# A change to a kernel

A Trainium2 kernel in Tile for eight cores. Each change is traced through the code before it is run; then its result is given, and at the end why.

## The inputs

From the reference program:

~~~python
D_MODEL = 2048
BATCH = 1
SEQ = 256
DEPTH = 1
MIX_W = D_MODEL // 2
DIFF_HEADS = 8
DIFF_HEAD_DIM = MIX_W // DIFF_HEADS // 2
DIFF_V_DIM = 2 * DIFF_HEAD_DIM
CONV_CH = MIX_W
CONV_WIDTH = 31
RET_HEADS = 8
RET_HEAD_DIM = MIX_W // RET_HEADS
N_BRANCH = 3
XATTN_HEADS = 4
XATTN_HEAD_DIM = D_MODEL // XATTN_HEADS
MEM_TOKENS = 256
FFN_HIDDEN = -(-8 * D_MODEL // (3 * 256)) * 256
ROPE_THETA = 10000.0
Q_BLOCK = 128
RET_CHUNK = 128
EPS = 1e-6
NEG_INF = -1e30
IN_SPLITS = [MIX_W, MIX_W, MIX_W,
             2 * CONV_CH,
             MIX_W, MIX_W, MIX_W, MIX_W,
             N_BRANCH * D_MODEL]
IN_COLS = sum(IN_SPLITS)
kernel_name = "hybrid_diffattn_conformer_retention_block"
_drawn_inputs = setup_float32
def setup_float32(seed: int = 0) -> dict:
    key = jax.random.key(0)
    ks = jax.random.split(key, 24)
    f32 = jnp.float32
    def nrm(k, shape, fan_in):
        return jax.random.normal(k, shape, f32) * fan_in ** -0.5
    def gain(k, shape):
        return 1.0 + 0.02 * jax.random.normal(k, shape, f32)
    return {
        "x": jax.random.normal(ks[0], (BATCH, SEQ, D_MODEL), f32),
        "mem": jax.random.normal(ks[1], (BATCH, MEM_TOKENS, D_MODEL), f32),
        "norm_mix": gain(ks[2], (DEPTH, D_MODEL)),
        "w_in": nrm(ks[3], (DEPTH, D_MODEL, IN_COLS), D_MODEL),
        "diff_lambda": 0.1 * jax.random.normal(ks[4], (DEPTH, 4, DIFF_HEAD_DIM), f32),
        "diff_subln": gain(ks[5], (DEPTH, DIFF_V_DIM)),
        "conv_w": nrm(ks[6], (DEPTH, CONV_WIDTH, CONV_CH), CONV_WIDTH),
        "conv_b": 0.02 * jax.random.normal(ks[7], (DEPTH, CONV_CH), f32),
        "conv_ln_g": gain(ks[8], (DEPTH, CONV_CH)),
        "conv_ln_b": 0.02 * jax.random.normal(ks[9], (DEPTH, CONV_CH), f32),
        "ret_gn_g": gain(ks[10], (DEPTH, MIX_W)),
        "w_branch": nrm(ks[11], (DEPTH, N_BRANCH, MIX_W, D_MODEL), MIX_W),
        "w_out": nrm(ks[12], (DEPTH, D_MODEL, D_MODEL), D_MODEL),
        "norm_xattn": gain(ks[13], (DEPTH, D_MODEL)),
        "norm_mem": gain(ks[14], (DEPTH, D_MODEL)),
        "xattn_wq": nrm(ks[15], (DEPTH, D_MODEL, D_MODEL), D_MODEL),
        "xattn_wkv": nrm(ks[16], (DEPTH, D_MODEL, 2 * D_MODEL), D_MODEL),
        "xattn_wo": nrm(ks[17], (DEPTH, D_MODEL, D_MODEL), D_MODEL),
        "norm_ffn": gain(ks[18], (DEPTH, D_MODEL)),
        "ffn_w13": nrm(ks[19], (DEPTH, D_MODEL, 2 * FFN_HIDDEN), D_MODEL),
        "ffn_w2": nrm(ks[20], (DEPTH, FFN_HIDDEN, D_MODEL), FFN_HIDDEN),
        "norm_final": gain(ks[21], (D_MODEL,)),
    }
def setup_float32(seed=0):
    import zlib
    import numpy as np
    out = dict(_drawn_inputs(seed))
    spreads = {}
    factors = {'norm_mix': 2.689,
     'diff_lambda': 8.0,
     'diff_subln': 5.912,
     'conv_b': 4.267,
     'conv_ln_g': 8.0,
     'conv_ln_b': 8.0,
     'ret_gn_g': 8.0,
     'norm_xattn': 8.0,
     'norm_mem': 8.0,
     'norm_ffn': 12.021,
     'norm_final': 7.615}
    for name, (base, spread) in spreads.items():
        noise = np.random.default_rng([zlib.crc32(name.encode()), seed]).standard_normal(out[name].shape)
        drawn = base * np.exp(spread * noise) if base else spread * noise
        out[name] = __import__('jax').numpy.asarray(drawn.astype(out[name].dtype))
    for name, factor in factors.items():
        out[name] = (out[name] * factor).astype(out[name].dtype)
    return out
def setup_inputs():
    return {k: jnp.asarray(v).astype(jnp.bfloat16) for k, v in setup_float32(0).items()}
~~~

## The kernel

This version passes the check below. Parts that the changes do not touch are left out, as marked.

~~~python
import math
import numpy as np
import ml_dtypes
import concourse.bass as bass
import concourse.tile as tile
from concourse import mybir
from concourse.replica_groups import get_cc_xor_peer_info
BF = mybir.dt.bfloat16
HF = mybir.dt.float16
F32 = mybir.dt.float32
ALU = mybir.AluOpType
ACTF = mybir.ActivationFunctionType
AX = mybir.AxisListType
# ... lines 14 to 16 left out
HID = 704
# ... lines 18 to 32 left out
def _tables():
    def bf(a):
        return np.asarray(a, np.float32).astype(ml_dtypes.bfloat16)
    ident = np.eye(128, dtype=np.float32)
# ... lines 37 to 44 left out
    mask = np.where(np.arange(128)[None, :] <= np.arange(128)[:, None], 0.0, -1e30)
# ... lines 46 to 59 left out
    dec = np.zeros((8, 128, 256), np.float64)
# ... lines 61 to 65 left out
def kernel(tc, ins, outs):
# ... lines 67 to 73 left out
    pid = nc.sync.partition_id()
# ... lines 75 to 81 left out
    with ExitStack() as st:
# ... lines 83 to 86 left out
            def tile(shape, dtype, name):
                if name in OFF:
                    return BIG.tile(shape, dtype, name=name, offset=OFF[name])
                return P_.tile(shape, dtype, name=name)
        st.enter_context(tc.manual_schedule(engines={mybir.EngineType.PE, mybir.EngineType.Pool, mybir.EngineType.DVE, mybir.EngineType.Activation}))
        WK = st.enter_context(tc.tile_pool(name="wk", bufs=2))
        nhalf = P.tile([128, 4], F32, name="nhalf")
        nc.gpsimd.memset(nhalf[:], -0.5)
        def rsq(dst, src):
            nc.gpsimd.tensor_tensor(dst, src, nhalf[0:src.shape[0], 0:src.shape[1]], op=ALU.pow)
        PS = st.enter_context(tc.tile_pool(name="ps", bufs=1, space=bass.MemoryType.PSUM))
        def psA(shape, name, dtype=F32):
            return PS.tile(shape, dtype, name=name, tag="A", bufs=4)
        def psB(shape, name, dtype=F32):
            return PS.tile(shape, dtype, name=name, tag="B", bufs=2)
        def psC(shape, name, dtype=F32):
# ... lines 103 to 110 stand in the diff
                    mybir.DependencyInfo(mybir.DependencyClass.Sync, mybir.DependencyReason.DATA),
                    reason="pace",
                )
            loads.append(d)
            return d
        xt = P.tile([128, 2, 2048], BF, name="xt")
        for t in range(2):
            load(xt[:, t, :], x[0, t * 128:(t + 1) * 128, :])
        ident = P.tile([128, 128], BF, name="ident")
        nc.scalar.dma_start(out=ident[:], in_=ident_d[:, :])
        gv = P.tile([32, 128], BF, name="gv")
        nc.scalar.dma_start(out=gv[0:16, :], in_=ins["norm_mix"][0, :].rearrange("(k p) -> k p", p=128))
        nc.scalar.dma_start(out=gv[16:32, :], in_=ins["norm_mem"][0, :].rearrange("(k p) -> k p", p=128))
        def colload(dst, col0, width, halves=2):
# ... lines 125 to 134 left out
        def gload(b):
            w_ = P.tile([128, 16, 256], BF, name=f"wg{b}")
# ... lines 137 to 141 left out
        nc.sync.dma_start(out=sv[31:32, :], in_=ins["conv_b"][:, :])
        nc.sync.dma_start(out=sv[32:33, :], in_=ins["conv_ln_g"][:, :])
        nc.sync.dma_start(out=sv[33:34, :], in_=ins["conv_ln_b"][:, :])
        nc.sync.dma_start(out=sv[34:35, :], in_=ins["ret_gn_g"][:, :])
        nc.sync.dma_start(out=sv[35:36, :], in_=ins["diff_subln"][:, :])
        nc.sync.dma_start(out=sv[36:38, :], in_=ins["norm_xattn"][0, :].rearrange("(k p) -> k p", p=128))
        nc.sync.dma_start(out=sv[38:40, :], in_=ins["norm_ffn"][0, :].rearrange("(k p) -> k p", p=128))
        packed = P.tile([128, 384], BF, name="packed")
        nc.sync.dma_start(out=packed[:], in_=packed_d[:, :])
        rotd, rotr, mask = packed[:, 0:128], packed[:, 128:256], packed[:, 256:384]
        wrq = P.tile([128, 16, 128], BF, name="wrq"); colload(wrq[:], 5120, 128)
        tabs = P.tile([128, 4, 256], HF, name="tabs")
        nc.sync.dma_start(out=tabs[:].rearrange("p a b -> p (a b)"), in_=trig_d[:, :])
# ... lines 155 to 160 stand in the diff
            for i, col in enumerate((7168, 8192, 2048)):
                load(wtk[:, hh * 8:hh * 8 + 8, i * 128:(i + 1) * 128],
# ... lines 163 to 173 stand in the diff
                self.ss = P.tile([128, 2], F32, name=f"{name}_ss")
                self.rc = P.tile([128, 2], F32, name=f"{name}_rc")
                self.s2 = P.tile([128, 2], F32, name=f"{name}_s2")
                self.junk = P.tile([128, 2048], BF, name=f"{name}_junk")
                self.out = P.tile([128, 2, 2048], HF, name=f"{name}n")
            def squares(self, t):
                src, junk = self.src, self.junk
                c = slice(t, t + 1)
                if t < self.dve_tiles:
                    nc.scalar.activation(junk[:, 0:1024], src[:, t, 0:1024], ACTF.Square, scale=2048 ** -0.5, accum_out=self.ss[:, c])
                    nc.vector.scalar_tensor_tensor(junk[:, 1024:2048], in0=src[:, t, 1024:2048], scalar=1.0 / 2048, in1=src[:, t, 1024:2048],
                                                   op0=ALU.mult, op1=ALU.mult, accum_out=self.s2[:, c])
                else:
                    nc.scalar.activation(junk[:], src[:, t, :], ACTF.Square, scale=2048 ** -0.5, accum_out=self.ss[:, c])
            def rstd(self, t):
                c = slice(t, t + 1)
                if t < self.dve_tiles:
                    nc.vector.tensor_scalar(self.rc[:, c], self.ss[:, c], self.s2[:, c], EPS, op0=ALU.add, op1=ALU.add)
                else:
                    nc.vector.tensor_scalar(self.rc[:, c], self.ss[:, c], EPS, None, op0=ALU.add)
                rsq(self.rc[:, c], self.rc[:, c])
            def scale(self, t):
                nc.vector.tensor_scalar(self.out[:, t, :], self.src[:, t, :], self.rc[:, t:t + 1], None, op0=ALU.mult)
        def rms_T(sT, sn, gsl, name, groups=range(4)):
            for g4 in groups:
                p = psA([128, 4, 256], f"{name}_tp{g4}", HF)
                for t in range(2):
                    for kk in range(4):
                        k = g4 * 4 + kk
                        nc.tensor.transpose(p[:, kk, t * 128:(t + 1) * 128], sn[:, t, k * 128:(k + 1) * 128], ident16[:])
                if g4 % 2 == 0:
                    nc.vector.tensor_tensor(
                        sT[:, g4 * 4:g4 * 4 + 4, :], p[:],
                        gcol[:, gsl + g4 * 4:gsl + g4 * 4 + 4].unsqueeze(2).broadcast_to([128, 4, 256]), op=ALU.mult)
                else:
                    for kk in range(4):
                        k = g4 * 4 + kk
                        nc.scalar.activation(sT[:, k, :], p[:, kk, :], ACTF.Copy, scale=gcol[:, gsl + k:gsl + k + 1])
        ident16 = P.tile([128, 128], HF, name="ident16")
# ... lines 213 to 229 stand in the diff
        nc.vector.tensor_copy(gcol[:], pt[:])
        xT = P.tile([128, 16, 256], HF, name="xT")
        rms_T(xT, xn, 0, "x")
        gload(2)
        def kload(dst, src, pieces=2):
            ks = 16 // pieces
            for hh in range(pieces):
                load(dst[:, hh * ks:(hh + 1) * ks, :],
                     src[hh * ks * 128:(hh + 1) * ks * 128, :].rearrange("(k p) c -> p k c", p=128))
        wb = P.tile([128, 3, 8, 256], BF, name="wb")
        for b in (1, 2, 0):
            load(wb[:, b], ins["w_branch"][0, b, :, :].rearrange("(k p) c -> p k c", p=128))
# ... lines 242 to 256 left out
        class Exchange:
# ... lines 258 to 260 left out
            def gather(self, i, dst, src):
                inc = self.cc.remote_dma_broadcast_einops(dst, src, remote_sem=self.cc.sems[i], repeat="R p f -> S p R f")
                self.cc.wait_inc(self.cc.sems[i], inc, acquire=[dst])
            def swap(self, i, dst, mine):
                for arm in tc.SwitchCoreId([mybir.EngineType.Pool], n=128):
                    par = arm.logical % 2
                    peer = get_cc_xor_peer_info(arm.logical, 1)
                    self.cc.remote_dma(dst[:, par], mine, remote_sem=self.cc.sems[i], pid=peer.peer_pid,
                                       routing_id=peer.peer_routing_id, dma_engine_mask=peer.peer_dma_mask)
                    self.cc.wait_inc(self.cc.sems[i], bin(peer.peer_dma_mask).count("1"), acquire=[dst[:, 1 - par]])
            def close(self):
                self.ctx.__exit__(None, None, None)
        def projT(w_, c0, name):
            p = psA([128, 256], name)
# ... lines 275 to 299 stand in the diff
        nc.vector.scalar_tensor_tensor(u[:, 30:286], in0=cth[:], scalar=1.0, in1=can[:], op0=ALU.add, op1=ALU.mult)
        gth = P.tile([128, 3, 2, 256], HF, name="gth")
        def gate(b, c):
            p = projT(wg[b], c * 128, f"pg{b}{c}")
            nc.scalar.activation(gth[:, b, c, :], p[:], ACTF.Tanh, scale=0.5)
        gate(0, 0)
        scol = P.tile([128, 40], F32, name="scol")
        pt2 = psC([128, 40], "pt_s", BF)
        nc.tensor.transpose(pt2[:], sv[:], ident[0:40, 0:40])
        nc.vector.tensor_copy(scol[:], pt2[:])
        lnh = P.tile([128, 2], F32, name="lnh")
        nc.vector.tensor_scalar_mul(lnh[:], scol[:, 32:34], 0.5)
        sub8 = P.tile([128, 1], F32, name="sub8")
        nc.vector.tensor_scalar_mul(sub8[:], scol[:, 35:36], 0.8)
        identf = P.tile([128, 128], F32, name="identf")
# ... lines 315 to 329 left out
        yc = P.tile([128, 256], F32, name="yc")
        nc.vector.tensor_scalar(yc[:], pconv[:], scol[:, 31:32], None, op0=ALU.add)
        ycb = WK.tile([128, 2, 256], HF, name="ycb", bufs=1)
        nc.scalar.activation(ycb[:, 0, :], pconv[:], ACTF.Identity, bias=scol[:, 31:32])
        nc.scalar.activation(ycb[:, 1, :], pconv[:], ACTF.Square, bias=scol[:, 31:32])
        rqT = rope_fin(prq, rqraw, rotr, 2, "rq")
        prk = projT(wrk, 0, "prk")
        rkraw = rope_raw(prk, "rk")
        pst = psB([128, 4], "pst")
# ... lines 339 to 341 left out
        nc.vector.tensor_copy(cst[:], pst[:])
        csta = P.tile([128, 8, 4], F32, name="csta")
# ... lines 344 to 349 stand in the diff
        ptk = []
        def tk_mm(t, hh):
            if hh == 0:
                ptk.append(psA([128, 384], f"ptk{t}"))
            for k in range(hh * 8, hh * 8 + 8):
                nc.tensor.matmul(ptk[t][:], lhsT=xT[:, k, t * 128:(t + 1) * 128], rhs=wtk[:, k, :], start=k == 0, stop=k == 15)
        def tk_fin(t):
            p = ptk[t]
            nc.vector.tensor_copy(rv[:, t, :], p[:, 0:128])
            nc.scalar.copy(dv[:, t, :], p[:, 256:384])
            th = WK.tile([128, 128], F32, name=f"rgth{t}", tag="rgth")
            nc.scalar.activation(th[:], p[:, 128:256], ACTF.Tanh, scale=0.5)
            nc.vector.scalar_tensor_tensor(rgs[:, t, :], in0=th[:], scalar=1.0, in1=p[:, 128:256], op0=ALU.add, op1=ALU.mult)
        yrT = P.tile([128, 256], HF, name="yrT")
        def ret_scores(t):
            sc = []
            for kb in range(t + 1):
                p = psB([128, 128], f"prs{t}{kb}")
                nc.tensor.matmul(p[:], lhsT=rkT[:, kb * 128:(kb + 1) * 128], rhs=rqT[:, t * 128:(t + 1) * 128], start=True, stop=True)
                s_ = WK.tile([128, 128], HF, name=f"rsc{t}{kb}", tag=f"rsc{kb}")
                d0 = 0 if kb == t else 128
                nc.vector.tensor_tensor(s_[:], p[:], dec[:, d0:d0 + 128], op=ALU.mult)
                sc.append(s_)
            return sc
# ... lines 374 to 385 left out
        def ret_norm(t, py, ba, rs):
            yn = WK.tile([128, 128], F32, name=f"ryn{t}", tag="ryn")
            nc.vector.tensor_scalar(yn[:], py[:], ba[:, 0:1], rs[:], op0=ALU.subtract, op1=ALU.mult)
            yb_ = WK.tile([128, 128], HF, name=f"ryb{t}", tag="ryb")
            nc.vector.scalar_tensor_tensor(yb_[:], in0=yn[:], scalar=0.5, in1=rgs[:, t, :], op0=ALU.mult, op1=ALU.mult)
            return yb_
        def ret_T(t, yb_):
            pT = psC([128, 128], f"pryT{t}", HF)
            nc.tensor.transpose(pT[:], yb_[:], ident16[:])
            nc.scalar.activation(yrT[:, t * 128:(t + 1) * 128], pT[:], ACTF.Copy, scale=scol[:, 34:35])
        gate(1, 0)
        rkT = rope_fin(prk, rkraw, rotr, 2, "rk")
        gate(1, 1)
        yall = P.tile([128, 3, 8, 256], HF, name="yall")
        kvs = P.tile([128, 4, 256], HF, name="kvs")
# ... lines 401 to 444 stand in the diff
        def diff_out(t, wT):
            py = psB([128, 128], f"pdy{t}")
            for kb in range(t + 1):
                nc.tensor.matmul(py[:], lhsT=wT[:, kb * 128:(kb + 1) * 128], rhs=dv[:, kb, :], start=kb == 0, stop=kb == t)
            jk = WK.tile([128, 128], F32, name=f"djk{t}", tag="djk")
            s2 = WK.tile([128, 1], F32, name=f"ds2{t}", tag="ds2")
            nc.scalar.activation(jk[:], py[:], ACTF.Square, accum_out=s2[:])
            nc.vector.tensor_scalar(s2[:], s2[:], 1.0 / 128, EPS, op0=ALU.mult, op1=ALU.add)
            rsq(s2[:], s2[:])
            return py, s2
        def diff_norm(t, py, s2):
            yn = WK.tile([128, 128], HF, name=f"dyn{t}", tag="dyn")
            nc.vector.tensor_scalar(yn[:], py[:], s2[:], None, op0=ALU.mult)
# ... lines 458 to 470 left out
        def kv_v(t):
            p = psA([128, 256], f"pv{t}")
            for k in range(16):
                nc.tensor.matmul(p[:], lhsT=mT[:, k, t * 128:(t + 1) * 128], rhs=wkv[:, k, 256:512], start=k == 0, stop=k == 15)
            nc.scalar.copy(kvs[:, 2 + t, :], p[:])
        mparts, pbr = {}, {}
        def branch(t, b):
            ts_ = slice(t * 128, (t + 1) * 128)
            p = psA([128, 2, 128], f"pbr{t}{b}")
            for c in range(2):
                for R in range(8):
                    nc.tensor.matmul(p[:, c, :], lhsT=wb[:, b, R, c * 128:(c + 1) * 128], rhs=yall[:, b, R, ts_], start=R == 0, stop=R == 7)
            pbr[t, b] = p
# ... lines 484 to 490 stand in the diff
                nc.vector.tensor_tensor(m[:], m[:], mparts[t, 1][:], op=ALU.add)
        def merge(t):
            mg = P.tile([128, 2, 128], HF, name=f"mgd{t}")
            nc.vector.tensor_tensor(mg[:], mparts[t, 2][:], mparts[t, 0][:], op=ALU.add)
            xm.gather(t, mga[t][:], mg[:].rearrange("p a b -> p (a b)"))
# ... lines 496 to 506 stand in the diff
        cm2 = WK.tile([128, 2], F32, name="cm2")
        nc.vector.tensor_tensor(cm2[:], csm[:, 0:2], csm[:, 0:2], op=ALU.mult)
# ... lines 509 to 554 stand in the diff
        wT0 = diff_T(0, dw0)
        d1 = diff_scores(1)
        mnorm.rstd(0)
        do0 = diff_out(0, wT0)
        mnorm.squares(1)
        branch(0, 1)
# ... lines 561 to 567 stand in the diff
        branch(0, 2)
        do1 = diff_out(1, wT1)
        diff_fin(0, yn0)
        finish(0, 2)
        yn1 = diff_norm(1, *do1)
# ... lines 573 to 608 stand in the diff
            for c in range(2):
                if c == 1 and mid:
                    mid()
                for k in range(16):
                    nc.tensor.matmul(p[:, c, :], lhsT=wout[:, k, c * 128:(c + 1) * 128], rhs=mga[:, k // 2, (k % 2) * 128:(k % 2 + 1) * 128], start=k == 0, stop=k == 15)
            x1 = P.tile([128, 2, 128], F32, name=f"x1{t}")
# ... lines 615 to 621 stand in the diff
            x1x.gather(t, x1a[t][:].bitcast(F32), pay[:].bitcast(F32))
        def q_mm(t, x1a):
            pq = psA([128, 4, 64], f"pq{t}")
            for d in range(4):
                for k in range(16):
                    nc.tensor.matmul(pq[:, d, :], lhsT=wq[:, k, d * 128:(d + 1) * 128],
                                     rhs=x1a[:, k // 2, bass.ds(par_pe * 64 + (k % 2) * 128, 64)], start=k == 0, stop=k == 15)
            qT = WK.tile([128, 4, 64], HF, name=f"qT{t}", tag="b", bufs=5)
            nc.scalar.copy(qT[:], pq[:])
            ss = WK.tile([128, 1], F32, name=f"xss{t}", tag="xss")
            nc.vector.tensor_reduce(ss[:], x1a[:, :, 256:258].bitcast(F32).rearrange("p r o -> p (r o)"), axis=AX.X, op=ALU.add)
            nc.vector.tensor_scalar(ss[:], ss[:], rc2[:, t:t + 1], rce[:, t:t + 1], op0=ALU.mult, op1=ALU.add)
            psel = psB([64, 1], f"psel{t}")
            nc.tensor.matmul(psel[:], lhsT=sel[:], rhs=ss[:], start=True, stop=True)
            sc = WK.tile([64, 1], F32, name=f"xsc{t}", tag="xsc")
# ... lines 637 to 660 stand in the diff
        def pv(t, wT):
            po = psB([128, 4, 64], f"pxo{t}")
            for d in range(4):
# ... lines 664 to 671 stand in the diff
                if c == 1 and mid:
                    mid()
                for k in range(16):
                    h, d = k // 4, k % 4
                    nc.tensor.matmul(p[:, c, :].rearrange("p (a b) -> p a b", a=2), lhsT=wo[:, k, c * 128:(c + 1) * 128],
                                     rhs=oa[:, 2 * h:2 * h + 2, d, :], start=k == 0, stop=k == 15)
            x2 = P.tile([128, 2, 128], F32, name=f"x2{t}")
            nc.vector.tensor_tensor(x2[:], p[:], x1[:], op=ALU.add)
            pay = P.tile([128, PW], BF, name=f"x2p{t}")
            nc.vector.memset(pay[:, 256:PW], 0.0)
# ... lines 682 to 689 stand in the diff
            nc.vector.tensor_tensor(lo[:], x2[:], hi[:], op=ALU.subtract)
            return x2a[t], hi, lo
        def ffn1(t, x2a, mid=None):
            ss = WK.tile([128, 1], F32, name=f"fss{t}", tag="fss")
            nc.vector.tensor_reduce(ss[:], x2a[:, :, 256:258].bitcast(F32).rearrange("p r o -> p (r o)"), axis=AX.X, op=ALU.add)
            r = WK.tile([128, 2], F32, name=f"fr{t}", tag="fr")
            nc.vector.tensor_scalar(ss[:], ss[:], 4.0 / 2048, 4 * EPS, op0=ALU.mult, op1=ALU.add)
            rsq(r[:, 0:1], ss[:])
            nc.vector.scalar_tensor_tensor(r[:, 1:2], in0=r[:, 0:1], scalar=2.0, in1=r[:, 0:1], op0=ALU.mult, op1=ALU.mult)
            act = P.tile([128, 768], BF, name=f"fact{t}")
            nc.vector.memset(act[:, HID:768], 0.0)
            for hh in range(2):
# ... lines 702 to 715 left out
        def act_send(t, act):
            aT = P.tile([128, 6, 128], BF, name=f"aT{t}")
            pT = psC([128, 6, 128], f"pfT{t}", BF)
# ... lines 719 to 721 left out
            nc.scalar.copy(aT[:, 3:6, :], pT[:, 3:6, :])
            ax.gather(t, aa[t][:].rearrange("p r a b -> p r (a b)"), aT[:].rearrange("p a b -> p (a b)"))
        def ffn2(t, aa, hi, lo, mid=None):
            p = psA([128, 256], f"pf2{t}")
            for i, v in enumerate((hi, lo)):
                for c in range(2):
                    nc.tensor.matmul(p[:, c * 128:(c + 1) * 128], lhsT=v[:, c, :], rhs=ident[:], start=i == 0 and c == 0, stop=False, skip_group_check=True)
# ... lines 729 to 731 left out
                for j in range(6):
                    nc.tensor.matmul(p[:], lhsT=aa[:, R, j, :], rhs=w2[:, R, j, :], start=False, stop=(R == 7 and j == 5), skip_group_check=True)
# ... lines 734 to 740 stand in the diff
            nc.vector.tensor_reduce(ss[:], fa[t][:, :, 256:258].bitcast(F32).rearrange("p r o -> p (r o)"), axis=AX.X, op=ALU.add)
            nc.vector.tensor_scalar(ss[:], ss[:], 1.0 / 2048, EPS, op0=ALU.mult, op1=ALU.add)
            rsq(ss[:], ss[:])
            o = P.tile([128, 8, 256], BF, name=f"o{t}")
            for q4 in range(2):
                sl = slice(q4 * 4, q4 * 4 + 4)
                nc.vector.tensor_scalar(o[:, sl, :], fa[t][:, sl, 0:256], ss[:], None, op0=ALU.mult)
                nc.sync.dma_start(out=out[0, t * 128:(t + 1) * 128, q4 * 1024:(q4 + 1) * 1024],
                                  in_=o[:, sl, :].rearrange("p a b -> p (a b)"))
        sel = P.tile([128, 64], F32, name="sel")
        nc.vector.tensor_copy(sel[:], identf[:, bass.ds((pid_dve % 2) * 64, 64)])
# ... lines 752 to 754 left out
        nc.vector.tensor_tensor(rc2[:], rcm[:], rcm[:], op=ALU.mult)
        rce = P.tile([128, 2], F32, name="rce")
        nc.vector.tensor_scalar_mul(rce[:], rc2[:], 512 * EPS)
        nc.vector.tensor_scalar_mul(rc2[:], rc2[:], 512.0 / 2048)
# ... lines 759 to 766 stand in the diff
            for t in range(2):
                nc.tensor.transpose(pr[:, c, t * 128:(t + 1) * 128], xs[:, t, c * 128:(c + 1) * 128], ident[:])
        nc.vector.tensor_copy(xres[:], pr[:])
        mga = [P.tile([128, 8, 256], HF, name=f"mga{t}") for t in range(2)]
        PAIR = [P.tile([128, 2, 2, 256], HF, name=n) for n in ("kh", "vh")]
# ... lines 772 to 783 left out
        x1a = [P.tile([128, 8, PW], HF, name=f"x1a{t}") for t in range(2)]
        x1x = Exchange([x1a[0][:], x1a[1][:], PAIR[1][:]], "x")
        def send1(t):
            x1_send(t, x1s[t][1], x1s[t][2])
# ... lines 788 to 794 stand in the diff
        own_half(0)
        x1x.swap(2, PAIR[1], kvs[:, 2:4, :])
        x1x.close()
        oa = [P.tile([128, 8, 4, 64], HF, name=f"oa{t}") for t in range(2)]
        ox = Exchange([oa[0][:], oa[1][:]], "o")
# ... lines 800 to 812 stand in the diff
        x2a = [P.tile([128, 8, PW], BF, name=f"x2a{t}") for t in range(2)]
        x2x = Exchange([x2a[0][:], x2a[1][:]], "x")
        def send2(t):
# ... lines 816 to 822 stand in the diff
        for R in range(8):
            if R < 7:
                load(w2[:, R], ins["ffn_w2"][0, R * HID:R * HID + 768, :].rearrange("(k p) c -> p k c", p=128))
            else:
                load(w2[:, R, 0:5, :], ins["ffn_w2"][0, R * HID:R * HID + 640, :].rearrange("(k p) c -> p k c", p=128))
                load(w2[0:64, R, 5, :], ins["ffn_w2"][0, R * HID + 640:(R + 1) * HID, :])
                load(w2[64:128, R, 5, :], ins["ffn_w2"][0, 0:64, :])
        load(gfin[:], ins["norm_final"][bass.ds(pid * 256, 256)].unsqueeze(0).broadcast_to([128, 256]))
# ... lines 831 to 843 left out
~~~

## The check

Each version is built for the chip and then run in the instruction-level simulator with its race detector on. The run must end, and the outputs must be finite and agree with the reference within bounds. A version can fail by a data race, a semaphore race, a deadlock, NaN or inf, wrong values, a read of memory that it has not written, or a refusal by the build. The simulator fills memory that was never written with NaN and refuses most reads of bytes that still belong to an earlier tile. Tile gives a tile its slot at its first write; tiles of one tag take their slots in the order in which the code first writes them, while other ready work may be reordered; a deadlock over slots is found when the kernel is built. The race detector takes semaphore waits and drains, with what follows from them, as order. Queue order serves between TensorE's matmuls and transposes, except in the row-tile case below; on another engine it does not order a compute instruction's write after an earlier compute instruction's read, whatever the distance. It also counts as data races, when nothing orders them, two engines on one PSUM bank and 32-partition quadrant, reads included; two matmuls from different row tiles of one tiling mode into one bank and quadrant; and two Pool instructions in which different Q7 cores both read or both write the same 16 partitions, the cores being counted from each operand's start partition. A wait on an engine's compute instruction covers its earlier compute instructions. Most reads of SBUF or PSUM bytes last written under another tensor's name are refused, padding included.

## Change 1, to the kernel above

~~~diff
--- before.py
+++ after.py
@@ -103,8 +103,14 @@
             return PS.tile(shape, dtype, name=name, tag="C", bufs=2)
         loads = []
         depth = [3]
-        def load(dst, src):
+        def load(dst, src, hold=None):
             d = nc.sync.dma_start(out=dst, in_=src)
+            if hold is not None:
+                tc.add_manual_dep(
+                    d.ins, hold.ins.name,
+                    mybir.DependencyInfo(mybir.DependencyClass.Sync, mybir.DependencyReason.DATA),
+                    reason="exchange first",
+                )
             if len(loads) >= depth[0]:
                 tc.add_manual_dep(
                     d.ins, loads[-depth[0]].ins.name,
@@ -155,6 +161,11 @@
         wrk = P.tile([128, 16, 128], BF, name="wrk"); colload(wrk[:], 6144, 128)
         dec = P.tile([128, 256], HF, name="dec")
         nc.sync.dma_start(out=dec[:], in_=dec_d[bass.ds(pid * 128, 128), :])
+        dl = P.tile([128, 4, 64], BF, name="dl")
+        nc.sync.dma_start(
+            out=dl[:].rearrange("p a b -> p (a b)"),
+            in_=ins["diff_lambda"][0, :, :].rearrange("a b -> (a b)").unsqueeze(0).broadcast_to([128, 256]),
+        )
         gload(1)
         wtk = P.tile([128, 16, 384], BF, name="wtk")
         for hh in range(2):
@@ -163,11 +174,6 @@
                      w_in[0, hh * 1024:(hh + 1) * 1024, bass.ds(pid * 128 + col, 128)].rearrange("(k p) c -> p k c", p=128))
         wdq = P.tile([128, 16, 128], BF, name="wdq"); colload(wdq[:], 0, 128)
         wdk = P.tile([128, 16, 128], BF, name="wdk"); colload(wdk[:], 1024, 128)
-        dl = P.tile([128, 4, 64], BF, name="dl")
-        nc.sync.dma_start(
-            out=dl[:].rearrange("p a b -> p (a b)"),
-            in_=ins["diff_lambda"][0, :, :].rearrange("a b -> (a b)").unsqueeze(0).broadcast_to([128, 256]),
-        )
         class Norm:
             def __init__(self, src, name, dve_tiles=0):
                 self.src, self.dve_tiles = src, dve_tiles
@@ -213,17 +219,20 @@
         nc.gpsimd.tensor_copy(ident16[:], ident[:])
         wsrc = P.tile([128, 256], HF, name="wsrc")
         nc.vector.memset(wsrc[:], 0.0)
-        def warm(n, name):
+        def warm(n, name, src=None):
+            src = dec if src is None else src
             p = psC([128, 256], name)
             for i in range(n):
-                nc.tensor.matmul(p[:], lhsT=wsrc[:, 0:128], rhs=wsrc[:], start=True, stop=True)
-        warm(40, "warm0")
-        xnorm = Norm(xt, "x", 1)
+                nc.tensor.matmul(p[:], lhsT=src[:, 0:128], rhs=src[:], start=True, stop=True)
+        warm(40, "warm0", wsrc)
+        xnorm = Norm(xt, "x", 2)
         xn, rx = xnorm.out, xnorm.rc
-        for t in range(2):
-            xnorm.squares(t)
-            xnorm.rstd(t)
-            xnorm.scale(t)
+        xnorm.squares(0)
+        xnorm.rstd(0)
+        xnorm.squares(1)
+        xnorm.rstd(1)
+        xnorm.scale(0)
+        xnorm.scale(1)
         gcol = P.tile([128, 32], F32, name="gcol")
         pt = psC([128, 32], "pt_g", BF)
         nc.tensor.transpose(pt[:], gv[:], ident[0:32, 0:32])
@@ -275,25 +284,28 @@
             for k in range(16):
                 nc.tensor.matmul(p[:], lhsT=w_[:, k, c0:c0 + 128], rhs=xT[:, k, :], start=k == 0, stop=k == 15)
             return p
-        def rope_raw(p, name):
+        def rope_raw(p, name, scale=1.0):
             raw = WK.tile([128, 256], HF, name=f"{name}_raw", tag="b", bufs=5)
-            nc.scalar.copy(raw[:], p[:])
+            nc.scalar.activation(raw[:], p[:], ACTF.Copy, scale=scale)
             return raw
-        def rope_fin(p, raw, rotm, ti, name):
+        def rope_fin(p, raw, rotm, ti, name, scale=None):
             pr_ = psB([128, 256], f"{name}_rot")
             nc.tensor.matmul(pr_[:], lhsT=rotm, rhs=raw[:], start=True, stop=True)
-            t1 = WK.tile([128, 256], F32, name=f"{name}_t1", tag="f", bufs=10)
-            nc.vector.tensor_tensor(t1[:], p[:], tabs[:, ti, :], op=ALU.mult)
-            t2 = WK.tile([128, 256], F32, name=f"{name}_t2", tag="f", bufs=10)
+            t1 = WK.tile([128, 256], F32, name=f"{name}_t1", tag="f", bufs=8)
+            if scale is None:
+                nc.vector.tensor_tensor(t1[:], p[:], tabs[:, ti, :], op=ALU.mult)
+            else:
+                nc.vector.scalar_tensor_tensor(t1[:], in0=p[:], scalar=scale, in1=tabs[:, ti, :], op0=ALU.mult, op1=ALU.mult)
+            t2 = WK.tile([128, 256], F32, name=f"{name}_t2", tag="f", bufs=8)
             nc.vector.tensor_tensor(t2[:], pr_[:], tabs[:, ti + 1, :], op=ALU.mult)
             o = P.tile([128, 256], HF, name=f"{name}_o")
             nc.vector.tensor_tensor(o[:], t1[:], t2[:], op=ALU.add)
             return o
         pca = projT(wca, 0, "pca")
-        can = WK.tile([128, 256], F32, name="can", tag="f", bufs=10)
+        can = WK.tile([128, 256], F32, name="can", tag="f", bufs=8)
         nc.scalar.activation(can[:], pca[:], ACTF.Copy, scale=0.5)
         pcb = projT(wcb, 0, "pcb")
-        cth = WK.tile([128, 256], F32, name="cth", tag="f", bufs=10)
+        cth = WK.tile([128, 256], F32, name="cth", tag="f", bufs=8)
         nc.scalar.activation(cth[:], pcb[:], ACTF.Tanh, scale=0.5)
         u = P.tile([128, 286], HF, name="u")
         nc.vector.memset(u[:, 0:30], 0.0)
@@ -344,6 +356,14 @@
         xc = Exchange([csta[:]], "c")
         xc.gather(0, csta[:], cst[:])
         xc.close()
+        lp = P.tile([128, 2, 64], F32, name="lp")
+        nc.vector.tensor_tensor(lp[:], dl[:, 0::2, :], dl[:, 1::2, :], op=ALU.mult)
+        ls = P.tile([128, 2], F32, name="ls")
+        nc.vector.tensor_reduce(ls[:], lp[:], axis=AX.X, op=ALU.add)
+        le = P.tile([128, 2], F32, name="le")
+        nc.scalar.activation(le[:], ls[:], ACTF.Exp)
+        nlam = P.tile([128, 1], F32, name="nlam")
+        nc.vector.scalar_tensor_tensor(nlam[:], in0=le[:, 1:2], scalar=-0.2, in1=le[:, 0:1], op0=ALU.add, op1=ALU.subtract)
         rv = P.tile([128, 2, 128], HF, name="rv")
         dv = P.tile([128, 2, 128], HF, name="dv")
         rgs = P.tile([128, 2, 128], F32, name="rgs")
@@ -401,44 +421,33 @@
         yaT = P.tile([128, 256], HF, name="yaT")
         def diff_scores(t):
             kw = (t + 1) * 128
-            ps = []
+            p = psB([128, 2, 256], f"pds{t}")
             for m in range(2):
-                p = psB([128, 256], f"pds{t}{m}")
                 sl = slice(m * 64, m * 64 + 64)
                 if t == 1:
-                    nc.tensor.matmul(p[:, 0:128], lhsT=dqT[sl, 128:256], rhs=dkT[sl, 0:128], start=True, stop=True)
-                nc.tensor.matmul(p[:, t * 128:kw], lhsT=dqT[sl, t * 128:kw], rhs=dkT[sl, t * 128:kw], start=True, stop=False)
-                nc.tensor.matmul(p[:, t * 128:kw], lhsT=ident[:], rhs=mask, start=False, stop=True)
-                ps.append(p)
-            es, coef, mxs = [], [], []
+                    nc.tensor.matmul(p[:, m, 0:128], lhsT=dqT[sl, 128:256], rhs=dkT[sl, 0:128], start=True, stop=True)
+                nc.tensor.matmul(p[:, m, t * 128:kw], lhsT=dqT[sl, t * 128:kw], rhs=dkT[sl, t * 128:kw], start=True, stop=False)
+                nc.tensor.matmul(p[:, m, t * 128:kw], lhsT=ident[:], rhs=mask, start=False, stop=True)
+            mx = WK.tile([128, 2], F32, name=f"dmx{t}", tag="dmx")
+            nc.vector.tensor_reduce(mx[:], p[:, :, 0:kw], axis=AX.X, op=ALU.max, negate=True)
+            e = WK.tile([128, 2, 256], HF, name=f"de{t}", tag="de")
+            sm = WK.tile([128, 2], F32, name=f"dsm{t}", tag="dsm")
             for m in range(2):
-                p = ps[m]
-                mx = WK.tile([128, 1], F32, name=f"dmx{t}{m}", tag=f"dmx{m}")
-                nc.vector.tensor_reduce(mx[:], p[:, 0:kw], axis=AX.X, op=ALU.max)
-                mxs.append(mx)
-            for m in range(2):
-                p, mx = ps[m], mxs[m]
-                nc.vector.tensor_scalar_mul(mx[:], mx[:], -0.125)
-                e = WK.tile([128, 256], F32, name=f"de{t}{m}", tag="f", bufs=10)
-                sm = WK.tile([128, 1], F32, name=f"dsm{t}{m}", tag=f"dsm{m}")
-                nc.scalar.activation(e[:, 0:kw], p[:, 0:kw], ACTF.Exp, bias=mx[:], scale=0.125, accum_out=sm[:])
-                es.append(e)
-                coef.append(sm)
-            return es, coef
-        def diff_weights(t, es, coef):
+                nc.scalar.activation(e[:, m, 0:kw], p[:, m, 0:kw], ACTF.Exp, bias=mx[:, m:m + 1], accum_out=sm[:, m:m + 1])
+            return e, sm
+        def diff_weights(t, e, sm):
+            nc.vector.reciprocal(sm[:], sm[:])
+            dg = WK.tile([128, 2, 128], HF, name=f"ddg{t}", tag="ddg")
+            nc.vector.tensor_scalar(dg[:, 0, :], ident16[:], sm[:, 0:1], None, op0=ALU.mult)
+            nc.vector.tensor_scalar(dg[:, 1, :], ident16[:], sm[:, 1:2], nlam[:], op0=ALU.mult, op1=ALU.mult)
+            return e, dg
+        def diff_T(t, edg):
+            e, dg = edg
             kw = (t + 1) * 128
-            for m in range(2):
-                nc.vector.reciprocal(coef[m][:], coef[m][:])
-            nc.vector.tensor_tensor(coef[1][:], coef[1][:], nlam[:], op=ALU.mult)
-            nc.vector.tensor_scalar(es[1][:, 0:kw], es[1][:, 0:kw], coef[1][:], None, op0=ALU.mult)
-            w_ = WK.tile([128, 256], HF, name=f"dw{t}", tag="b", bufs=5)
-            nc.vector.scalar_tensor_tensor(w_[:, 0:kw], in0=es[0][:, 0:kw], scalar=coef[0][:], in1=es[1][:, 0:kw], op0=ALU.mult, op1=ALU.add)
-            return w_
-        def diff_T(t, w_):
-            kw = (t + 1) * 128
-            pT = psC([128, 256], f"pdwT{t}", HF)
+            pT = psC([128, 256], f"pdwT{t}")
             for kb in range(t + 1):
-                nc.tensor.transpose(pT[:, kb * 128:(kb + 1) * 128], w_[:, kb * 128:(kb + 1) * 128], ident16[:])
+                for m in range(2):
+                    nc.tensor.matmul(pT[:, kb * 128:(kb + 1) * 128], lhsT=e[:, m, kb * 128:(kb + 1) * 128], rhs=dg[:, m, :], start=m == 0, stop=m == 1)
             wT = WK.tile([128, 256], HF, name=f"dwT{t}", tag="b", bufs=5)
             nc.vector.tensor_copy(wT[:, 0:kw], pT[:, 0:kw])
             return wT
@@ -484,7 +493,7 @@
         def finish(t, b):
             ts_ = slice(t * 128, (t + 1) * 128)
             p = pbr[t, b]
-            m = WK.tile([128, 2, 128], F32, name=f"mg{t}{b}", tag="f", bufs=10)
+            m = WK.tile([128, 2, 128], F32, name=f"mg{t}{b}", tag="f", bufs=8)
             nc.vector.scalar_tensor_tensor(m[:], in0=gth[:, b, :, ts_], scalar=1.0, in1=p[:], op0=ALU.add, op1=ALU.mult)
             mparts[t, b] = m
             if b == 2:
@@ -496,11 +505,6 @@
         xy = Exchange([yall[:, 0], yall[:, 1], yall[:, 2]], "y")
         tk_mm(0, 0)
         tk_mm(1, 0)
-        tk_mm(0, 1)
-        tk_fin(0)
-        tk_mm(1, 1)
-        tk_fin(1)
-        rsc0 = ret_scores(0)
         csm = WK.tile([128, 4], F32, name="csm")
         nc.vector.tensor_reduce(csm[:], csta[:].rearrange("p r f -> p f r"), axis=AX.X, op=ALU.add)
         nc.vector.tensor_scalar(csm[:], csm[:], 1.0 / 1024, None, op0=ALU.mult)
@@ -509,46 +513,44 @@
         nc.vector.tensor_tensor(csm[:, 2:4], csm[:, 2:4], cm2[:], op=ALU.subtract)
         nc.vector.tensor_scalar(csm[:, 2:4], csm[:, 2:4], 0.0, EPS, op0=ALU.max, op1=ALU.add)
         rsq(csm[:, 2:4], csm[:, 2:4])
+        tk_mm(0, 1)
+        pcs = psB([128, 512], "pcs")
+        for i in range(4):
+            nc.tensor.matmul(pcs[:, i * 128:(i + 1) * 128], lhsT=csm[:, i:i + 1].broadcast_to([128, 128]), rhs=identf[:], start=True, stop=True)
+        cmu = P.tile([128, 2, 256], F32, name="cmu")
+        nc.scalar.copy(cmu[:].rearrange("p a b -> p (a b)"), pcs[:])
+        tk_fin(0)
+        tk_mm(1, 1)
+        ycn = WK.tile([128, 256], F32, name="ycn", tag="f", bufs=8)
+        nc.vector.tensor_tensor(ycn[:], yc[:], cmu[:, 0, :], op=ALU.subtract)
+        nc.vector.tensor_tensor(ycn[:], ycn[:], cmu[:, 1, :], op=ALU.mult)
+        zh = WK.tile([128, 256], F32, name="zh", tag="f", bufs=8)
+        nc.vector.tensor_scalar(zh[:], ycn[:], lnh[:, 0:1], lnh[:, 1:2], op0=ALU.mult, op1=ALU.add)
+        zth = WK.tile([128, 256], F32, name="zth", tag="f", bufs=8)
+        nc.scalar.activation(zth[:], zh[:], ACTF.Tanh)
+        ybT = P.tile([128, 256], HF, name="ybT")
+        nc.vector.scalar_tensor_tensor(ybT[:], in0=zth[:], scalar=1.0, in1=zh[:], op0=ALU.add, op1=ALU.mult)
+        tk_fin(1)
+        xy.gather(1, yall[:, 1], ybT[:])
+        rsc0 = ret_scores(0)
         pdq = projT(wdq, 0, "pdq")
-        dqraw = rope_raw(pdq, "dq")
+        dqraw = rope_raw(pdq, "dq", 0.125)
         rsc1 = ret_scores(1)
         ro0 = ret_out(0, rsc0)
         pdk = projT(wdk, 0, "pdk")
         dkraw = rope_raw(pdk, "dk")
         ryb0 = ret_norm(0, *ro0)
         ro1 = ret_out(1, rsc1)
-        pcs = psB([128, 512], "pcs")
-        for i in range(4):
-            nc.tensor.matmul(pcs[:, i * 128:(i + 1) * 128], lhsT=csm[:, i:i + 1].broadcast_to([128, 128]), rhs=identf[:], start=True, stop=True)
-        cmu = P.tile([128, 2, 256], F32, name="cmu")
-        nc.scalar.copy(cmu[:].rearrange("p a b -> p (a b)"), pcs[:])
-        dqT = rope_fin(pdq, dqraw, rotd, 0, "dq")
+        dqT = rope_fin(pdq, dqraw, rotd, 0, "dq", 0.125)
         ryb1 = ret_norm(1, *ro1)
         gate(2, 0)
         dkT = rope_fin(pdk, dkraw, rotd, 0, "dk")
-        ycn = WK.tile([128, 256], F32, name="ycn", tag="f", bufs=10)
-        nc.vector.tensor_tensor(ycn[:], yc[:], cmu[:, 0, :], op=ALU.subtract)
-        nc.vector.tensor_tensor(ycn[:], ycn[:], cmu[:, 1, :], op=ALU.mult)
-        zh = WK.tile([128, 256], F32, name="zh", tag="f", bufs=10)
-        nc.vector.tensor_scalar(zh[:], ycn[:], lnh[:, 0:1], lnh[:, 1:2], op0=ALU.mult, op1=ALU.add)
-        zth = WK.tile([128, 256], F32, name="zth", tag="f", bufs=10)
-        nc.scalar.activation(zth[:], zh[:], ACTF.Tanh)
-        ybT = P.tile([128, 256], HF, name="ybT")
-        nc.vector.scalar_tensor_tensor(ybT[:], in0=zth[:], scalar=1.0, in1=zh[:], op0=ALU.add, op1=ALU.mult)
-        xy.gather(1, yall[:, 1], ybT[:])
         ret_T(0, ryb0)
         ret_T(1, ryb1)
         xy.gather(2, yall[:, 2], yrT[:])
-        lp = P.tile([128, 2, 64], F32, name="lp")
-        nc.vector.tensor_tensor(lp[:], dl[:, 0::2, :], dl[:, 1::2, :], op=ALU.mult)
-        ls = P.tile([128, 2], F32, name="ls")
-        nc.vector.tensor_reduce(ls[:], lp[:], axis=AX.X, op=ALU.add)
-        le = P.tile([128, 2], F32, name="le")
-        nc.scalar.activation(le[:], ls[:], ACTF.Exp)
-        nlam = P.tile([128, 1], F32, name="nlam")
-        nc.vector.scalar_tensor_tensor(nlam[:], in0=le[:, 1:2], scalar=-0.2, in1=le[:, 0:1], op0=ALU.add, op1=ALU.subtract)
         d0 = diff_scores(0)
         gate(2, 1)
+        warm(7, "warm1")
         mnorm = Norm(memt, "m")
         mnorm.squares(0)
         dw0 = diff_weights(0, *d0)
@@ -561,7 +563,9 @@
         dw1 = diff_weights(1, *d1)
         yn0 = diff_norm(0, *do0)
         mnorm.scale(0)
+        mnorm.rstd(1)
         finish(0, 1)
+        mnorm.scale(1)
         branch(1, 1)
         wT1 = diff_T(1, dw1)
         finish(1, 1)
@@ -573,36 +577,37 @@
         branch(1, 2)
         diff_fin(1, yn1)
         xy.gather(0, yall[:, 0], yaT[:])
-        mnorm.rstd(1)
-        mnorm.scale(1)
         finish(1, 2)
         mT = P.tile([128, 16, 256], HF, name="mT")
         rms_T(mT, mnorm.out, 16, "m")
         xy.close()
+        wo = P.tile([128, 16, 256], BF, name="wo"); kload(wo[:], ins["xattn_wo"][0, :, :])
         w13 = P.tile([128, 16, 2 * HID], BF, name="w13")
-        for q4 in range(8):
-            hh, s_, kh_ = q4 // 4, q4 // 2 % 2, q4 % 2
-            for g in range(2):
-                k0 = kh_ * 8 + g * 4
-                load(w13[:, k0:k0 + 4, s_ * HID + hh * 352:s_ * HID + (hh + 1) * 352],
-                     ins["ffn_w13"][0, k0 * 128:(k0 + 4) * 128, bass.ds(pid * HID + s_ * 5632 + hh * 352, 352)]
-                     .rearrange("(k p) c -> p k c", p=128))
+        w13_parts = []
+        for q4 in range(16):
+            hh, s_, k0 = q4 // 8, q4 // 4 % 2, q4 % 4 * 4
+            w13_parts.append((w13[:, k0:k0 + 4, s_ * HID + hh * 352:s_ * HID + (hh + 1) * 352],
+                              ins["ffn_w13"][0, k0 * 128:(k0 + 4) * 128, bass.ds(pid * HID + s_ * 5632 + hh * 352, 352)]
+                              .rearrange("(k p) c -> p k c", p=128)))
+        def feed(n, hold=None):
+            for _ in range(min(n, len(w13_parts))):
+                load(*w13_parts.pop(0), hold=hold)
         par_pe = pid_pe % 2
         PW = 264
-        def pack_pre(pay, val, gcols, name, scale=None):
+        def pack_pre(pay, val, gcols, name, factor=None):
             sq = WK.tile([128, 2, 128], BF, name=f"{name}_sq", tag="b", bufs=5)
             nc.scalar.activation(sq[:], val, ACTF.Square)
+            if factor is not None:
+                nc.vector.tensor_tensor(pay[:, 0:256].rearrange("p (a b) -> p a b", a=2), val[:], factor, op=ALU.mult)
+                return sq
             for c in range(2):
-                if scale is None:
-                    nc.vector.tensor_scalar(pay[:, c * 128:(c + 1) * 128], val[:, c, :], gcols[:, c:c + 1], None, op0=ALU.mult)
-                else:
-                    nc.vector.scalar_tensor_tensor(pay[:, c * 128:(c + 1) * 128], in0=val[:, c, :], scalar=gcols[:, c:c + 1], in1=scale, op0=ALU.mult, op1=ALU.mult)
+                nc.vector.tensor_scalar(pay[:, c * 128:(c + 1) * 128], val[:, c, :], gcols[:, c:c + 1], None, op0=ALU.mult)
             return sq
         def pack_post(pay, sq, name):
             p = psB([128, 1], f"{name}_ps")
             for c in range(2):
                 nc.tensor.matmul(p[:], lhsT=sq[:, c, :], rhs=ones[:, 0:1], start=c == 0, stop=c == 1)
-            nc.vector.tensor_copy(pay[:, 256:258].bitcast(F32), p[:])
+            return nc.vector.tensor_copy(pay[:, 256:258].bitcast(F32), p[:])
         def wout_mm(t, mga, mid=None):
             ts_ = slice(t * 128, (t + 1) * 128)
             p = psA([128, 2, 128], f"pwo{t}")
@@ -615,7 +620,7 @@
             nc.vector.scalar_tensor_tensor(x1[:], in0=p[:], scalar=0.5, in1=xres[:, :, ts_], op0=ALU.mult, op1=ALU.add)
             pay = P.tile([128, PW], HF, name=f"x1p{t}")
             nc.vector.memset(pay[:, 256:PW], 0.0)
-            sq = pack_pre(pay, x1, scol[:, 36:38], f"x1{t}", rxm[:, ts_])
+            sq = pack_pre(pay, x1, scol[:, 36:38], f"x1{t}", grx[:, :, ts_])
             return x1, pay, sq
         def x1_send(t, pay, sq):
             pack_post(pay, sq, f"x1{t}")
@@ -637,24 +642,27 @@
             nc.vector.tensor_copy(sc[:], psel[:])
             rsq(sc[:], sc[:])
             return qT, sc
-        def scores(t, qT, sc):
+        def scores_mm(t, qT):
             p = psB([64, 256], f"pxs{t}")
             for d in range(4):
                 nc.tensor.matmul(p[:], lhsT=qT[:, d, :], rhs=PAIR[0][:, d // 2, d % 2, :], start=d == 0, stop=d == 3)
+            return p
+        def softmax(t, p, sc):
             mx = WK.tile([64, 1], F32, name=f"xmx{t}", tag="xmx")
             nc.vector.tensor_reduce(mx[:], p[:], axis=AX.X, op=ALU.max)
             nc.vector.scalar_tensor_tensor(mx[:], in0=mx[:], scalar=-1.0, in1=sc[:], op0=ALU.mult, op1=ALU.mult)
-            e = WK.tile([64, 256], F32, name=f"xe{t}", tag="f", bufs=10)
+            e = WK.tile([64, 256], HF, name=f"xe{t}", tag="b", bufs=5)
             sm = WK.tile([64, 1], F32, name=f"xsm{t}", tag="xsm")
             nc.scalar.activation(e[:], p[:], ACTF.Exp, bias=mx[:], scale=sc[:], accum_out=sm[:])
             nc.vector.reciprocal(sm[:], sm[:])
-            pn = WK.tile([64, 256], HF, name=f"xpn{t}", tag="b", bufs=5)
-            nc.vector.tensor_scalar(pn[:], e[:], sm[:], None, op0=ALU.mult)
-            return pn
-        def pT_(t, pn):
-            pT = psC([128, 2, 64], f"pxT{t}", HF)
+            dg = WK.tile([64, 64], HF, name=f"xdg{t}", tag="xdg")
+            nc.vector.tensor_scalar(dg[:], ident16[0:64, 0:64], sm[:], None, op0=ALU.mult)
+            return e, dg
+        def pT_(t, edg):
+            e, dg = edg
+            pT = psC([128, 2, 64], f"pxT{t}")
             for mt in range(2):
-                nc.tensor.transpose(pT[:, mt, :], pn[:, mt * 128:(mt + 1) * 128], ident16[0:64, 0:64])
+                nc.tensor.matmul(pT[:, mt, :], lhsT=e[:, mt * 128:(mt + 1) * 128], rhs=dg[:], start=True, stop=True)
             wT = WK.tile([128, 2, 64], HF, name=f"xwT{t}", tag="b", bufs=5)
             nc.vector.tensor_copy(wT[:], pT[:])
             return wT
@@ -664,8 +672,9 @@
                 for mt in range(2):
                     nc.tensor.matmul(po[:, d, :], lhsT=PAIR[1][:, d // 2, mt, (d % 2) * 128:(d % 2 + 1) * 128], rhs=wT[:, mt, :], start=mt == 0, stop=mt == 1)
             oT = P.tile([128, 4, 64], HF, name=f"oT{t}")
-            nc.vector.tensor_copy(oT[:], po[:])
+            d = nc.scalar.copy(oT[:], po[:])
             ox.gather(t, oa[t][:].rearrange("p r a b -> p r (a b)"), oT[:].rearrange("p a b -> p (a b)"))
+            return d
         def wo_mm(t, oa, x1, mid=None):
             p = psA([128, 2, 128], f"pxwo{t}")
             for c in range(2):
@@ -682,8 +691,9 @@
             sq = pack_pre(pay, x2, scol[:, 38:40], f"x2{t}")
             return x2, pay, sq
         def x2_send(t, x2, pay, sq):
-            pack_post(pay, sq, f"x2{t}")
+            d = pack_post(pay, sq, f"x2{t}")
             x2x.gather(t, x2a[t][:].bitcast(F32), pay[:].bitcast(F32))
+            feed(16, d)
             hi = P.tile([128, 2, 128], BF, name=f"x2h{t}")
             nc.scalar.copy(hi[:], x2[:])
             lo = P.tile([128, 2, 128], BF, name=f"x2l{t}")
@@ -734,7 +744,7 @@
             pay = P.tile([128, PW], BF, name=f"fp{t}")
             nc.vector.memset(pay[:, 256:PW], 0.0)
             nc.vector.tensor_tensor(pay[:, 0:256], p[:], gfin[:], op=ALU.mult)
-            jk = WK.tile([128, 256], F32, name=f"fjk{t}", tag="f", bufs=10)
+            jk = WK.tile([128, 256], F32, name=f"fjk{t}", tag="f", bufs=8)
             nc.scalar.activation(jk[:], p[:], ACTF.Square, accum_out=pay[:, 256:258].bitcast(F32))
             final[0].gather(t, fa[t][:].bitcast(F32), pay[:].bitcast(F32))
             ss = WK.tile([128, 1], F32, name=f"gss{t}", tag="gss")
@@ -759,8 +769,9 @@
         pb = psB([128, 256], "prxb")
         for t in range(2):
             nc.tensor.matmul(pb[:, t * 128:(t + 1) * 128], lhsT=rcm[:, t:t + 1].broadcast_to([128, 128]), rhs=identf[:], start=True, stop=True)
-        rxm = P.tile([128, 256], F32, name="rxm")
-        nc.vector.tensor_copy(rxm[:], pb[:])
+        grx = P.tile([128, 2, 256], F32, name="grx")
+        for c in range(2):
+            nc.vector.tensor_scalar(grx[:, c, :], pb[:], scol[:, 36 + c:37 + c], None, op0=ALU.mult)
         xres = P.tile([128, 2, 256], F32, name="xres")
         pr = psC([128, 2, 256], "pr", BF)
         for c in range(2):
@@ -788,7 +799,6 @@
         x1s[0] = wout_mm(0, mga[0])
         x1s[1] = wout_mm(1, mga[1], lambda: send1(0))
         depth[0] = 2
-        wo = P.tile([128, 16, 256], BF, name="wo"); kload(wo[:], ins["xattn_wo"][0, :, :])
         kv_v(0)
         send1(1)
         kv_v(1)
@@ -800,13 +810,20 @@
         qs = [None, None]
         pn = [None, None]
         qs[0] = q_mm(0, x1a[0])
-        pn[0] = scores(0, *qs[0])
+        ps0 = scores_mm(0, qs[0][0])
+        pn[0] = softmax(0, ps0, qs[0][1])
         qs[1] = q_mm(1, x1a[1])
         wT_0 = pT_(0, pn[0])
         own_half(1)
-        pn[1] = scores(1, *qs[1])
-        pv(0, wT_0)
-        pv(1, pT_(1, pn[1]))
+        ps1 = scores_mm(1, qs[1][0])
+        feed(7)
+        feed(1, pv(0, wT_0))
+        pn[1] = softmax(1, ps1, qs[1][1])
+        warm(3, "warm2")
+        wT_1 = pT_(1, pn[1])
+        warm(3, "warm3")
+        feed(4, pv(1, wT_1))
+        warm(10, "warm4")
         ox.close()
         x2s = [None, None]
         r2 = [None, None]
@@ -816,7 +833,9 @@
             r2[t] = x2_send(t, *x2s[t])
         x2s[0] = wo_mm(0, oa[0], x1s[0][0])
         x2s[1] = wo_mm(1, oa[1], x1s[1][0], lambda: send2(0))
+        warm(3, "warm5")
         send2(1)
+        warm(4, "warm6")
         x2x.close()
         gfin = P.tile([128, 256], BF, name="gfin")
         w2 = P.tile([128, 8, 6, 256], BF, name="w2")
~~~

### Trace

1. Hunks in order.
 - `load` gains `hold`, a Sync edge from a named instruction.
 - The `dl` load moves up.
 - `warm` takes `src`, `dec` by default, in tag C.
 - `xnorm` uses two DVE tiles.
 - `rope_raw`/`rope_fin` take a scale; tag "f" goes from 10 to 8.
 - The `nlam` chain moves up.
 - `diff_scores` puts both maps in one psB tile [128,2,256]; `diff_T` multiplies by diagonal tiles.
 - The conv normalisation and `xy.gather(1)` move up.
 - `mnorm.rstd(1)`/`scale(1)` move up.
 - `wo` loads earlier; `w13` comes in 16 fed parts.
 - `grx` replaces `rxm`.
 - Cross attention splits into `scores_mm`/`softmax` and uses `dg`; `oT` is copied by ScalarE.
 - `warm1` to `warm6` are added.

2. `hold`: `d.ins` gets an edge from `hold.ins.name`. The holds are the return of `nc.scalar.copy(oT...)` and of `pack_post`'s `nc.vector.tensor_copy`, both issued before the load. `feed(7)`, `feed(1, ...)`, `feed(4, ...)` give 12 of 16 parts; `feed(16, d)` in the first `x2_send` pops 4 and the second pops none. Part 0 is hh=0, s_=0, k0=0; part 7 is hh=0, s_=1, k0=12; part 15 is hh=1, s_=1, k0=12. All 2×2×4 blocks of `w13` are covered before `ffn1`. Neither held instruction needs `w13`, so no cycle appears.

3. `wo` is written before `wout_mm`. Does its space belong to a tile still read there? The `OFF` table is left out, so the printed lines show no overlap. The later `w13` writes have the same limit.

4. `xnorm`: `squares(1)` now writes `s2[:, 1:2]` on VectorE with `accum_out`, and `rstd(1)` adds it to `ss`. Each half is scaled to a mean over 2048: (2048^-0.5)² on ScalarE and 1/2048 on VectorE. Both scales follow both `rstd` calls. `junk` is rewritten by the same engine on the same halves, with Tile tracking the accesses.

5. Rope scale: `dqraw` carries 0.125 into the rotation, and `t1` is `p*0.125*tabs`. So `dqT` is 0.125 times its old value, and the Exp drops its `scale=0.125`. The mask product adds 0 or -1e30 after scaling, still zero after Exp. `negate=True` gives minus the maximum, which is the bias wanted. Every row has an unmasked diagonal, so `sm` is at least 1.

6. One psB tile holds both maps: 2×256×4 = 2048 bytes, one bank. Trip m=0 takes `dqT[0:64]`, row tile 0; m=1 takes `dqT[64:128]`, row tile 64. Is this two row tiles of one mode in one bank and quadrant? At t=0 the queue is: K=64 at row 0; K=128 mask, `start=False`; K=64 at row 64; K=128 mask. At t=1 it is two K=64 products at row 0, the K=128 mask, two at row 64, the mask. The two row tiles are never adjacent: a full-height product into the same bank stands between them each time. That product is of another tiling mode, so queue order serves on both sides of it, and it chains m=0 before m=1. The order rests on that chain.

7. Accumulation in that bank: m=1's `start=True` clears the whole bank's bits, as the Trainium skill's PSUM page states, but not data. The m=0 group has already ended with its mask product. At t=1, `p[:, 0, 0:128]` is complete before `p[:, 0, 128:256]` starts. No open group loses its bits. VectorE's reduction reads after all writes, and the Exp reads follow through its result.

8. `diff_T`: the output [key, query] sums e[q', key]·dg[q', query], with dg diagonal 1/sm0 and nlam/sm1. Start at m=0 and stop at m=1 close kb=0 before kb=1. This is the transposed weight with the same coefficients. `e` is written in columns 0:kw only and read only there: 0:128 at t=0, 0:256 at t=1. `nlam` is written before `diff_weights`; its `dl` load precedes. Both pointer scalars are fp32, so they share a dtype, as one instruction requires.

9. Tag "f" with 8: after the rope tiles come six `mg` tiles, and `mparts` keeps at most six. The score exponentials have left the tag. Eight suffice.

10. Tag "b" with 5 around cross attention: qT0, xe0, qT1, xwT0, xe1, xwT1. When xe1 is written, qT0, xe0, qT1 and xwT0 have their readers issued earlier: `scores_mm`, `pT_` and `pv(0)`. No wait points forward.

11. psB: `pxs0`, `psel1`, `pxs1`, `pxo0`, `pxo1` on two slots. `pxs1` stays until `softmax(1)`, issued after `pv(0)`. `pxo0` takes the slot of `psel1`, whose copy is in `q_mm(1)`. `pv(0)` does not need `softmax(1)`, and `pxo1` follows both. Pool's wait in `ox.gather` does not block `softmax`, which uses no Pool. No deadlock.

12. psB for the moved `pcs`: `pst` was copied earlier, and ScalarE's `cmu` copy frees `pcs`. `csm` comes from VectorE and Pool before `pcs` is issued on PE, so the wait runs backward in program order. Exchange indices remain 1, 2, 0. The conv send does not depend on retention, so an earlier Pool wait closes no loop across cores.

13. Warm tiles: each takes a C slot that nobody reads, as for `warm0`. `dec` is loaded whole, [128,256], before `warm1`. Whether the left-out table places it on bytes used again after `ret_scores` is not shown; no printed tile replaces it. `wsrc` is used only by `warm0`.

14. `pT_`: K=64 at row 0 only, two single products on separate columns of one bank; `dg` is [64,64] from `ident16`. po/`oT` are [128,4,64], a ScalarE copy from PSUM into SBUF, legal.

15. `grx[:, c, :]` = `pb` × `scol[:, 36+c]`, the same factor as before; it is written before `wout_mm(0)`. The product with `x1` has both inputs in SBUF, starting at partition 0.

16. `mnorm.rstd(1)` follows `squares(1)`, issued before `branch(0, 1)`. `scale(1)` follows `rstd(1)`, and `rms_T` reads later.

17. Space: `de` +2 KiB, `ddg` +1 KiB, `grx` +1 KiB net, `xdg` 256 bytes, less 2 KiB from "f". Growth is small and the total cannot be formed.

18. The riskiest new access is m=1's row-tile-64 write into the bank of m=0; the line with `lhsT=ident[:], rhs=mask` between them orders it. The unseen placement of `wo` and `dec` is the remaining doubt. The forecast is that the check is passed.

Verdict before the run: it passes the check (chance of passing: 69 in 100).

### Result

The version failed with a data race.

~~~text
concourse.bass_interp.WorkerRaceCondition: Worker process crashed during simulation: 1 (exit code 1), 2 (exit code 1), 3 (exit code 1), 4 (exit code 1), 5 (exit code 1), 6 (exit code 1), 7 (exit code 1), 8 (exit code 1)
Worker 1 raised bass_rust.PsumBankConflict: PSUM bank conflict (core 0): PE WRITE(pds0_779) and the earlier PE WRITE(pds0_779) both use PSUM bank 6, partitions 0-31, and nothing orders them: the earlier instruction is PE instruction #664 and engine PE is only synchronized with PE instructions through #658. PSUM collision: two Tensor Engine matmuls from different row tiles (stationary operands at SBUF partitions 0 and 64, tiling mode 64x128) write the same PSUM bank quadrant (partitions 0-127 and 0-127) without ordering. The PE array runs different row tiles of one tiling mode concurrently; on  [cut]
Prior Instruction I-780 :  PE Matmult wait:S[DVE_88]>=81 out=[dt.float32@pds0_779_set:[[512, 128], [1, 128]]] in=[dt.float16@dk_o_769_set:[[256, 64], [1, 128]], dt.float16@dq_o_739_set:[[256, 64], [1, 128]]] start_tensor_calc=True stop_tensor_calc=False tile_size=(64, 128) tile_position=(0, 0) ldweights=False  layer=timed_kernel
Current Instruction I-782 :  PE Matmult out=[dt.float32@pds0_779_set+256:[[512, 128], [1, 128]]] in=[dt.float16@dk_o_769_set+16384:[[256, 64], [1, 128]], dt.float16@dq_o_739_set+16384:[[256, 64], [1, 128]]] start_tensor_calc=True stop_tensor_calc=False tile_size=(64, 128) tile_position=(64, 0) ldweights=False  layer=timed_kernel
Prior Instruction Traceback:
File "kernel.py", line 551, in kernel
d0 = diff_scores(0)
File "kernel.py", line 429, in diff_scores
nc.tensor.matmul(p[:, m, t * 128:kw], lhsT=dqT[sl, t * 128:kw], rhs=dkT[sl, t * 128:kw], start=True, stop=False)
~~~

## Trying a fix

In `diff_scores(0)`, I-780 and I-782 both write `pds0_779` in bank 6. I-780 is PE instruction #664, m=0, tile position (0, 0); I-782 is m=1, (64, 0), 256 columns further on. Both use tiling mode 64x128, and PE is synchronized only through #658. The text is cut after "on". The full-height mask product between them waits for nothing, so it orders neither row tile; step 6 trusted it wrongly. The line `p = psB([128, 2, 256], f"pds{t}")` set this off, where each map had its own tile; t=1 repeats it. A repair can separate the banks, or add a completed wait or an explicit drain. One psB tile per map needs no stall and keeps the rest of the change. No other printed product starts at row 64.

~~~diff
--- before.py
+++ after.py
@@ -422,17 +422,20 @@
         def diff_scores(t):
             kw = (t + 1) * 128
-            p = psB([128, 2, 256], f"pds{t}")
+            ps = []
             for m in range(2):
+                p = psB([128, 256], f"pds{t}{m}")
                 sl = slice(m * 64, m * 64 + 64)
                 if t == 1:
-                    nc.tensor.matmul(p[:, m, 0:128], lhsT=dqT[sl, 128:256], rhs=dkT[sl, 0:128], start=True, stop=True)
-                nc.tensor.matmul(p[:, m, t * 128:kw], lhsT=dqT[sl, t * 128:kw], rhs=dkT[sl, t * 128:kw], start=True, stop=False)
-                nc.tensor.matmul(p[:, m, t * 128:kw], lhsT=ident[:], rhs=mask, start=False, stop=True)
+                    nc.tensor.matmul(p[:, 0:128], lhsT=dqT[sl, 128:256], rhs=dkT[sl, 0:128], start=True, stop=True)
+                nc.tensor.matmul(p[:, t * 128:kw], lhsT=dqT[sl, t * 128:kw], rhs=dkT[sl, t * 128:kw], start=True, stop=False)
+                nc.tensor.matmul(p[:, t * 128:kw], lhsT=ident[:], rhs=mask, start=False, stop=True)
+                ps.append(p)
             mx = WK.tile([128, 2], F32, name=f"dmx{t}", tag="dmx")
-            nc.vector.tensor_reduce(mx[:], p[:, :, 0:kw], axis=AX.X, op=ALU.max, negate=True)
+            for m in range(2):
+                nc.vector.tensor_reduce(mx[:, m:m + 1], ps[m][:, 0:kw], axis=AX.X, op=ALU.max, negate=True)
             e = WK.tile([128, 2, 256], HF, name=f"de{t}", tag="de")
             sm = WK.tile([128, 2], F32, name=f"dsm{t}", tag="dsm")
             for m in range(2):
-                nc.scalar.activation(e[:, m, 0:kw], p[:, m, 0:kw], ACTF.Exp, bias=mx[:, m:m + 1], accum_out=sm[:, m:m + 1])
+                nc.scalar.activation(e[:, m, 0:kw], ps[m][:, 0:kw], ACTF.Exp, bias=mx[:, m:m + 1], accum_out=sm[:, m:m + 1])
             return e, sm
         def diff_weights(t, e, sm):
~~~

Each map's products now go to a bank of their own, and a later tile in either slot waits for the reduction and Exp that read the old one. Two score tiles fill both B slots, but their readers are issued inside `diff_scores`, before `diff_out` needs a slot, so no deadlock is expected. SBUF space is unchanged. What the first fault may have hidden is everything after `d0`: late reads of `dec` by `warm` and the early `wo` load rest on left-out placements. Chance of passing: 76 in 100.

The patched version passed the check.

The run confirms that a bank per map removes the conflict, and that the late `dec` reads and early `wo` load, guessed at from left-out placements, are accepted. The patched version was not run on a chip. It cures the fault and gives up the shared tile and the single reduction over both maps; both B slots now hold scores. "waits for nothing" is not shown: no printed line gives the mask product's waits.

## Why change 1 failed

The rule that decides the case stands in the check: queue order serves between TensorE's matmuls and transposes, except for two matmuls from different row tiles of one tiling mode into one bank and quadrant. The Trainium skill's PSUM page says the same of the chip: different row tiles may not access one bank at the same time, and software has to keep them apart. Disjoint columns do not help. Before the change, `psB([128, 256], f"pds{t}{m}")` gave each map its own tile, and so its own bank.

That page measured such pairs on trn2 as error 1004 or silently wrong sums, so a chip may be exposed too; whether the intervening mask product would keep these two apart there is not run.

The trace in hindsight. Step 6 named the right pair, bank and row tiles, then closed with "That product is of another tiling mode, so queue order serves on both sides of it, and it chains m=0 before m=1." The chaining was assumed. The check counts as order semaphore waits and drains, with what follows from them, and no printed line puts either between the two products.

Step 18 repeated the claim. Step 7's argument on accumulation is sound in program order, and so did not touch the concurrency.

Step 11 speaks of "Pool's wait in `ox.gather`" and step 12 of "an earlier Pool wait"; the `wait_inc` is none, because `self.cc.wait_inc(self.cc.sems[i], inc, acquire=[dst])` without `block_collective=True` only declares the coming count and holds no engine. This core's later accesses of `dst` wait for it. Their finding of no deadlock does not suffer, and the patched version passes with the rest of the change in place.

To carry over. When a change merges PSUM tiles written by matmuls whose stationary operands start at different SBUF partitions with K below 128, check that different row tiles of one tiling mode still write different banks or different 32-partition quadrants, or that a semaphore wait or a drain orders them. Queue order through an intervening full-height matmul does not count as order between them.
